# A change to a kernel

A Trainium2 kernel in raw Bass. Each change is traced through the code before it is run; then its result is given, and at the end why.

## The inputs

From the reference program:

~~~python
D_MODEL = 1024
BATCH = 1
SEQ = 512
DEPTH = 2
CTX_LEN = 256
GRID_W = 64
MIX_WIDTH = D_MODEL
GLA_HEADS = 4
GLA_DV = MIX_WIDTH // 2 // GLA_HEADS
GLA_DK = GLA_DV // 2
GLA_RANK = 16
GLA_TAU = 16.0
GLA_CHUNK = 64
GLA_K_W = GLA_HEADS * GLA_DK
GLA_V_W = GLA_HEADS * GLA_DV
FOURIER_GROUPS = 4
FOURIER_WIDTH = MIX_WIDTH // 4
CONV_GROUPS = 4
CONV_WIDTH = MIX_WIDTH - GLA_V_W - FOURIER_WIDTH
CONV_K = 3
FFN_HIDDEN = -(-8 * D_MODEL // (3 * 256)) * 256
RMS_EPS = 1e-6
N_MOD = 6
STATE_COLS = GLA_K_W + GLA_V_W + 2 * GLA_RANK
IN_COLS = STATE_COLS + GLA_K_W + GLA_V_W + FOURIER_WIDTH + 3 * CONV_WIDTH
STATE_SPLITS = [GLA_K_W, GLA_K_W + GLA_V_W, GLA_K_W + GLA_V_W + GLA_RANK]
kernel_name = "hybrid_gla_fourier_conv_dit_block"
_drawn_inputs = setup_inputs
def setup_inputs(seed: int = 0) -> dict:
    key = jax.random.key(seed)
    ks = jax.random.split(key, 24)
    f32 = jnp.float32
    D = D_MODEL
    def nrm(k, shape, scale):
        return jax.random.normal(k, shape, f32) * scale
    def gain(k, shape):
        return 1.0 + 0.05 * jax.random.normal(k, shape, f32)
    return {
        "x": nrm(ks[0], (BATCH, SEQ, D), 1.0),
        "c": nrm(ks[1], (BATCH, D), 1.0),
        "ctx": nrm(ks[2], (BATCH, CTX_LEN, D), 1.0),
        "c_ctx": nrm(ks[3], (D,), 1.0),
        "w_mod": nrm(ks[4], (DEPTH, D, N_MOD * D), 0.5 * D ** -0.5),
        "b_mod": nrm(ks[5], (DEPTH, N_MOD * D), 0.02),
        "g_mix_pre": gain(ks[6], (DEPTH, D)),
        "g_mix_post": gain(ks[7], (DEPTH, D)),
        "g_ffn_pre": gain(ks[8], (DEPTH, D)),
        "g_ffn_post": gain(ks[9], (DEPTH, D)),
        "w_in": nrm(ks[10], (DEPTH, D, IN_COLS), D ** -0.5),
        "w_dec_f": nrm(ks[11], (DEPTH, GLA_RANK, GLA_K_W), GLA_RANK ** -0.5),
        "b_dec_f": nrm(ks[12], (DEPTH, GLA_K_W), 0.1),
        "w_dec_b": nrm(ks[13], (DEPTH, GLA_RANK, GLA_K_W), GLA_RANK ** -0.5),
        "b_dec_b": nrm(ks[14], (DEPTH, GLA_K_W), 0.1),
        "gla_norm_w": gain(ks[15], (DEPTH, GLA_V_W)),
        "conv_w": nrm(ks[16], (DEPTH, CONV_K, CONV_WIDTH), CONV_K ** -0.5),
        "conv_b": nrm(ks[17], (DEPTH, CONV_WIDTH), 0.02),
        "w_out": nrm(ks[18], (DEPTH, MIX_WIDTH, D), MIX_WIDTH ** -0.5),
        "w_ffn_in": nrm(ks[19], (DEPTH, D, 2 * FFN_HIDDEN), D ** -0.5),
        "w_ffn_out": nrm(ks[20], (DEPTH, FFN_HIDDEN, D), FFN_HIDDEN ** -0.5),
    }
def setup_inputs(seed=0):
    import zlib
    import numpy as np
    out = dict(_drawn_inputs(seed))
    spreads = {}
    factors = {'ctx': 2.79,
     'c_ctx': 4.06,
     'g_mix_post': 3.214,
     'g_ffn_post': 3.18,
     'b_dec_f': 4.914,
     'b_dec_b': 4.862,
     'gla_norm_w': 5.357,
     'conv_b': 8.0}
    for name, (base, spread) in spreads.items():
        noise = np.random.default_rng([zlib.crc32(name.encode()), seed]).standard_normal(out[name].shape)
        drawn = base * np.exp(spread * noise) if base else spread * noise
        out[name] = __import__('jax').numpy.asarray(drawn.astype(out[name].dtype))
    for name, factor in factors.items():
        out[name] = (out[name] * factor).astype(out[name].dtype)
    return out
~~~

## The kernel

This version passes the check below. Parts that the changes do not touch are left out, as marked.

~~~python
from contextlib import ExitStack
import numpy as np
import concourse.bass as bass
from concourse import mybir
from concourse.alu_op_type import AluOpType as ALU
F32 = mybir.dt.float32
F32R = mybir.dt.float32r
I32 = mybir.dt.int32
ACT = mybir.ActivationFunctionType
P = 128
DEPTH, D, SEQ, CTX = 2, 1024, 512, 256
TOK = SEQ + CTX
KT = D // P
TT_ALL, TT_LAT = TOK // P, SEQ // P
HEADS, DK, DV, RANK, CHUNK = 4, 64, 128, 16, 64
HID = 2816 // P
BLOCKS = (8, 8, 6)
EPS = 1e-6
LN_SET = "natural_log_exp_and_others"
KW, VW, FW = HEADS * DK, HEADS * DV, 256
C_LR = KW + VW
C_Q = C_LR + 2 * RANK
C_R = C_Q + KW
C_F = C_R + VW
C_B, C_C, C_U = C_F + FW, C_F + 2 * FW, C_F + 3 * FW
W_IN = ([("lr", 0, C_LR)] + [("k", j, j * P) for j in range(2)] + [("v", j, KW + j * P) for j in range(4)]
        + [("r", j, C_R + j * P) for j in range(4)] + [("q", j, C_Q + j * P) for j in range(2)]
        + [("f", j, C_F + j * P) for j in range(2)] + [("c", j, C_C + j * P) for j in range(2)]
        + [("u", j, C_U + j * P) for j in range(2)] + [("b", j, C_B + j * P) for j in range(2)])
STATE_NAMES = ("lr", "k", "v")
STEPS = [(0, 4), (1, 5), (0, 5), (1, 4), (0, 0), (1, 3), (0, 1), (1, 2), (0, 2), (1, 1), (0, 3), (1, 0)]
MC = 66
FILLS = ((5, 5, 5, 5, 5, 5), (5, 5, 5, 3))
PB, PG, PCW, PCB, PGN, PCOLS = 0, 48, 80, 86, 88, 92
def tiles_of(L):
    return (4, 5, 0, 1, 2, 3) if L == 0 else (0, 1, 2, 3)
def fill_of(L, tt):
    sizes = FILLS[0] + FILLS[1]
    at = len(FILLS[0]) * L + tiles_of(L).index(tt)
    return sum(sizes[:at]), sizes[at]
def before_fill(L, tt):
    return (FILLS[0] + FILLS[1])[len(FILLS[0]) * L + tiles_of(L).index(tt) - 1]
def build_order():
    order = [("start", 0, 0, 8), ("sums", 0, 0), ("start", 0, 8, 8), ("prenorm", 0, 0)]
    mod = [16]
    def mods(L, n):
        if L == 0:
            if mod[0] > 16:
                order.append(("mturn", 0) + before[0])
            if mod[0] < 48:
                before[0] = (mod[0], n)
                order.append(("mod", 0, mod[0], n))
                mod[0] += n
    before = [None]
    for L in range(DEPTH):
        z, t, s, d = list(range(TT_ALL)), list(range(6)), list(range(12)), list(range(12))
        for x, (name, j, _) in enumerate(W_IN):
            order.append(("proj", L, x))
            mods(L, 2 if x < 11 else 1)
            if 1 <= x <= 3:
                order.append(("z", L, z.pop(0)))
                order.append(("z", L, z.pop(0)))
            if 4 <= x <= 8:
                order.append(("turn", L, t.pop(0)))
            if x == 4:
                order.append(("turn", L, t.pop(0)))
            if x >= 10:
                if s:
                    order.append(("suffix", L, s.pop(0)))
                if x >= 11 and d:
                    order.append(("dstate", L, d.pop(0)))
        while d:
            if s:
                order.append(("suffix", L, s.pop(0)))
            order.append(("dstate", L, d.pop(0)))
        tiles = tiles_of(L)
        for tt in tiles:
            order.append(("four", L, tt))
        mods(L, 0)
        for g in (0, 1):
            order.append(("gate", L, tiles[0], g))
        for s4 in range(5 if L == 0 else 4):
            order.append(("dft", L, s4))
        if L == 0:
            order.append(("modend", 0))
        for a, tt in enumerate(tiles):
            order.append(("score", L, tt))
            order.append(("fill", L, tt))
            if a + 1 < len(tiles):
                for g in (0, 1):
                    order.append(("gate", L, tiles[a + 1], g))
# ... lines 92 to 99 left out
        first = 0
# ... lines 101 to 108 left out
ORDER = build_order()
def chunks_of(e):
    kind, L = e[0], e[1]
    if kind == "start":
        return [("mod", L, m) for m in range(e[2], e[2] + e[3])]
    if kind == "fill":
        m, n = fill_of(L, e[2])
        return [("mod", 1, i) for i in range(m, m + n)]
    if kind == "mod":
        return [("mod", L, e[2] + j) for j in range(e[3])]
    if kind == "proj":
        return [("in", L, W_IN[e[2]][2])]
    if kind == "dft":
        return [("dft", e[2])]
    if kind == "wout":
        return [("out", L, m) for m in range(KT)]
    if kind == "ffn_in":
        out = []
        for p in range(e[3], e[3] + BLOCKS[e[2]]):
            out += [("fin", L, p), ("fin", L, HID + p)]
        return out
    if kind == "ffn_out":
        first = sum(BLOCKS[:e[2]])
        return [("fout", L, m, first, BLOCKS[e[2]]) for m in range(KT)]
    return []
def tokens(L, name=None):
    return TOK if L == 0 or name in STATE_NAMES else SEQ
def segments(T):
    return [(0, SEQ, 0)] + ([(SEQ, TOK, 1)] if T > SEQ else [])
def norm_tokens(e):
    return TOK if e[1] == 0 or (e[0] != "postnorm" and e[2] == 0) else SEQ
class Plan:
    def __init__(self):
        self.n0, self.full, self.before, self.evac, self.acc = {}, {}, {}, {}, {}
        n, used, kinds, copies, acc = 0, dict.fromkeys(("A0", "A1", "N0", "N1", "G0", "G1"), 0), {}, {}, 0
        g = 0
        for e in ORDER:
# ... lines 146 to 155 left out
            elif kind in ("z", "turn", "four"):
                if kind == "turn":
                    units = ["G0", "G1"]
                else:
                    units = [f"G{g % 2}"]
                    g += 1
            elif kind == "mod" and e[2] == 16:
                units = ["N0"]
            elif kind == "suffix":
                units = ["N1"]
            elif kind == "dstate":
                units = ["G0", "G1"]
            elif kind == "gate":
# ... lines 169 to 199 left out
                self.full[e] = kinds[fk]
        self.total = n
    @staticmethod
    def tile_turn(L, tt):
        return tiles_of(L).index(tt) % 2
PLAN = Plan()
N_MOD0 = 16
LOW_V = (0, 3, 5, 7)
RAW, RING = 2, 4
N_CHUNKS = PLAN.total
def bass_hybrid_block(nc: bass.Bass, stream, xT, pos_row, pos_col, cols, wdec, masks, mats, wide, x_keep, out):
    with ExitStack() as ctx:
        def sb(name, shape, dt=F32, stack=None):
            return (stack or ctx).enter_context(nc.sbuf_tensor(name, shape, dt))
        def sem(name):
            return ctx.enter_context(nc.semaphore(name))
# ... lines 216 to 228 left out
        eps = sb("eps", [P, 1])
# ... lines 230 to 237 left out
            raw0 = sb("raw0", [P, N_MOD0, 1024], stack=start)
# ... lines 239 to 245 left out
                rstd = sb("rstd", [P, TOK], stack=norm)
# ... lines 247 to 253 left out
        with mix:
# ... lines 255 to 259 left out
            S = sb("S", [P, 2, 12, 2, DV], stack=mix)
# ... lines 261 to 264 left out
                mrow = sb("mrow", [4, 2 * P], stack=early)
# ... lines 266 to 270 left out
            uF = vst
            cv = zs[:, :, :].rearrange("p a b -> p (a b)")[:, 0:TOK]
            with late:
                E = sb("E", [P, 2, 2, 3, 2, P], stack=late)
                Pm = sb("Pm", [P, 2, 2, 2, 2, P], stack=late)
                osq = sb("osq", [P, 4 * P], stack=late)
                frow = sb("frow", [4, 5 * P], stack=late)
                rb = sb("rb", [P, 2, 4, P], stack=late)
        def ps(name, n):
            return ctx.enter_context(nc.psum_tensor(name, [P, n], F32))
        A = [ps("A0", 1024), ps("A1", 1024)]
        N = ps("N", 1024)
        G = [ps("G0", 512), ps("G1", 512)]
        first_in = [sem(f"first_in{j}") for j in range(N_MOD0)]
        raw_in = [sem(f"raw_in{j}") for j in range(RAW)]
        hi_done, lo_done, chunk_used = sem("hi_done"), sem("lo_done"), sem("chunk_used")
        free = {u: sem(f"free_{u}") for u in ("A0", "A1", "N0", "N1", "G0", "G1")}
        full = {k: sem(f"full_{k}") for k in
                ("z", "turn", "suffix", "dstate", "four", "gate", "score", "o", "msq", "postnorm")}
        par_in, consts_in, x_in, wd_in = sem("par_in"), sem("consts_in"), sem("x_in"), sem("wd_in")
        x_kept, x_back, out_sent = sem("x_kept"), sem("x_back"), sem("out_sent")
        eps_set = sem("eps_set")
        c_ready, csil_ready, c4hi_ready = sem("c_ready"), sem("csil_ready"), sem("c4hi_ready")
# ... lines 294 to 300 left out
        ssq_ready, rstd_ready, xnew_ready, sq_ready, sq_used = (
            sem("ssq_ready"), sem("rstd_ready"), sem("xnew_ready"), sem("sq_ready"), sem("sq_used"))
        haff_ready, hhi_ready = sem("haff_ready"), sem("hhi_ready")
        hlo_ready_p, hlo_ready_v, yn_ready = sem("hlo_ready_p"), sem("hlo_ready_v"), sem("yn_ready")
        mod_read, coef_step, mrow_ready, mod_turned = sem("mod_read"), sem("coef_step"), sem("mrow_ready"), sem("mod_turned")
        sel_in, c4_zero = sem("sel_in"), sem("c4_zero")
        ghi_ready, g_ready = sem("ghi_ready"), sem("g_ready")
        dve_step, act_step = sem("dve_step"), sem("act_step")
        def col(L, at, n=1):
            return par[:, L * PCOLS + at:L * PCOLS + at + n]
        def turn(L, tt):
            return tiles_of(L).index(tt) % 2
        def nth(L, tt):
            return 6 * L + tiles_of(L).index(tt)
        def lo_wait(eng, n):
            eng.wait_ge(lo_done, n - N_MOD0 + 1)
        def read_out(eng, e):
            for u, before in PLAN.before[e]:
                eng.wait_ge(free[u], before + 1)
        def proj(L, name, j):
            return ("proj", L, [w[:2] for w in W_IN].index((name, j)))
        def pre_no(L, which):
            return 2 * L + which
        def h_wait(eng, q, k):
            behind = sum(v < k for v in LOW_V)
            if k in LOW_V:
                eng.wait_ge(hlo_ready_v, len(LOW_V) * q + behind + 1)
            else:
                eng.wait_ge(hlo_ready_p, (KT - len(LOW_V)) * q + k - behind + 1)
        def unit_of(e):
            u = PLAN.before[e][0][0]
            return G[int(u[1])][:, :]
        def o_at(b, h):
            pr, hp = divmod(h, 2)
            return A[b][:, hp * 512 + pr * P:hp * 512 + (pr + 1) * P]
        def o_all(b, mean):
            return A[b][:, :].rearrange("p (q m r) -> p q m r", q=2, m=2)[:, :, mean, :]
        def y_all(h, tt):
            return h[:, 0:4, tt * P:(tt + 1) * P].rearrange("p (r q) t -> p q r t", q=2)
        block = ctx.enter_context(nc.Block())
        @block.sync
        def _(sp):
            for n in range(N_MOD0 + RAW):
                if n < N_MOD0:
                    sp.dma_start(raw0[:, n, :], stream[n]).then_inc(first_in[n], 16)
                else:
                    sp.dma_start(raw[:, n % RAW, :], stream[n]).then_inc(raw_in[n % RAW], 16)
            first = N_MOD0 + RAW
            with sp.Fori(0, (N_CHUNKS - first) // RAW, 1) as i:
                for j in range(RAW):
                    sp.wait_ge(lo_done, RAW * i + (j + 1))
                    sp.dma_start(raw[:, j, :], stream[RAW * i + (first + j)]).then_inc(raw_in[j], 16)
            for n in range(N_CHUNKS - (N_CHUNKS - first) % RAW, N_CHUNKS):
                lo_wait(sp, n - RAW)
                sp.dma_start(raw[:, n % RAW, :], stream[n]).then_inc(raw_in[n % RAW], 16)
        @block.gpsimd
        def _(pool):
            done = [N_MOD0]
            def low(n, i=None):
                at = n - N_MOD0 + 1
                pool.wait_ge(hi_done, at if i is None else 4 * i + at)
                pool.tensor_tensor(w_lo[:, n % RING, :], raw[:, n % RAW, :], w_hi[:, n % RING, :].bitcast(F32),
                                   ALU.subtract).then_inc(lo_done, 1)
            def low_until(end):
                n, rounds = done[0], (end - done[0]) // 4
                if rounds > 1:
                    with pool.Fori(0, rounds, 1) as i:
                        for j in range(4):
                            low(n + j, i)
                    n += 4 * rounds
                for m in range(n, end):
                    low(m)
                done[0] = end
            for e in ORDER:
                if e[0] == "postnorm":
                    low_until(min(N_CHUNKS, PLAN.n0[e] + RING))
                    T, no = norm_tokens(e), 2 * e[1] + e[2]
                    pool.wait_ge(rstd_ready, 2 * no + 2)
                    for k in range(1, KT, 2):
                        pool.tensor_tensor(y[:, k, 0:T], y[:, k, 0:T], rstd[:, 0:T], ALU.mult).then_inc(yn_ready, 1)
                elif e[0] == "prenorm":
                    low_until(PLAN.n0[e] + RING)
                    T, q = norm_tokens(e), pre_no(e[1], e[2])
                    for k in range(KT):
                        if k not in LOW_V:
                            pool.wait_ge(hhi_ready, KT * q + k + 1)
                            pool.tensor_tensor(h_lo[:, k, 0:T], y[:, k, 0:T], h_hi[:, k, 0:T].bitcast(F32),
                                               ALU.subtract).then_inc(hlo_ready_p, 1)
            low_until(N_CHUNKS)
        @block.tensor
        def _(pe):
            def unit_free(e):
                for u, before in PLAN.before[e]:
                    if before:
                        pe.wait_ge(free[u], before)
            def split_matmul(dst, n, T, k, src, first, last):
                s, (hi, lo) = n % RING, src
                wh, wl = w_hi[:, s, k * P:(k + 1) * P], w_lo[:, s, k * P:(k + 1) * P]
                for a, b, p in ((wh, hi, 0), (wh, lo, 1), (wl, hi, 2)):
                    for t0, t1, _ in segments(T):
                        m = pe.matmul(dst[:, t0:t1], a, b[:, k, t0:t1], start=(first and p == 0), stop=(last and p == 2))
                return m
            def project(dst, n, T, src, K=KT, ready=None):
                for k in range(K):
                    if ready:
                        ready(k)
                    m = split_matmul(dst, n, T, k, src, k == 0, k == K - 1)
                m.then_inc(chunk_used, 1)
            def mod_matmul(dst, n):
                for k in range(KT):
                    for w in (w_hi, w_lo):
                        m = pe.matmul(dst, c4[:, k, :], w[:, n % RING, k * P:(k + 1) * P],
                                      start=(k == 0 and w is w_hi), stop=(k == KT - 1 and w is w_lo))
                m.then_inc(chunk_used, 1)
            def mod_turn(dst, rows, sums):
                for j in range(rows.shape[1] // P):
                    m = pe.matmul(dst[:, 2 * j:2 * j + 2], rows[:, j * P:(j + 1) * P], sums, start=True, stop=True)
                return m
            mrows = [0]
            def mod_turn_next(dst, src, n):
                mrows[0] += 1
                pe.wait_ge(mrow_ready, mrows[0])
                return mod_turn(dst, src[:, 0:n * P], sel[:, :])
            H = (h_hi, h_lo)
            for e in ORDER:
                kind, L = e[0], e[1]
                n0 = PLAN.n0[e]
                if kind == "start":
                    pe.wait_ge(csil_ready, 1)
                    for m in range(e[2], e[2] + e[3]):
                        pe.wait_ge(first_in[m], 16)
                        for k in range(KT):
                            mm = pe.matmul(A[m // 8][0:2, (m % 8) * P:(m % 8 + 1) * P], csil[:, k, :],
                                           raw0[:, m, k * P:(k + 1) * P], start=(k == 0), stop=(k == KT - 1))
                        mm.then_inc(chunk_used, 1)
                    if e[2] == 0:
                        pe.wait_ge(sel_in, 16)
                    h = e[2] // 8
                    pe.wait_ge(free[f"A{h}"], 1)
                    mod_turn(G[0][:, 2 * e[2]:2 * e[2] + 16], mrow0[:, h * 1024:(h + 1) * 1024],
                             sel[0:2, :]).then_inc(mod_turned, 1)
                elif kind == "mod":
                    if e[2] == 16:
                        pe.wait_ge(c_ready, 1)
                        unit_free(e)
                    for j in range(e[3]):
                        lo_wait(pe, n0 + j)
                        mod_matmul(N[0:MC, 256 + j * P:256 + (j + 1) * P], n0 + j)
                elif kind == "mturn":
                    mm = mod_turn_next(N[:, 2 * e[2]:2 * (e[2] + e[3])], mrow, e[3])
                    if e[2] + e[3] == 48:
                        mm.then_inc(mod_turned, 1)
                elif kind == "fill":
                    b = turn(L, e[2])
                    unit_free(("o", L, e[2]))
                    m, n = fill_of(L, e[2])
                    if e[2] != tiles_of(L)[0]:
# ... lines 458 to 461 left out
                elif kind == "coef":
                    pe.wait_ge(free["N0"], PLAN.before[("score", L, tiles_of(L)[-1])][0][1] + 1)
                    mod_turn_next(N[:, 0:2 * FILLS[L][-1]], frow, FILLS[L][-1]).then_inc(mod_turned, 1)
                elif kind == "proj":
                    name, j, _ = W_IN[e[2]]
                    unit_free(e)
                    lo_wait(pe, n0)
                    ready = (lambda k: h_wait(pe, pre_no(L, 0), k)) if e[2] == 0 else None
                    project(A[PLAN.acc[e]], n0, tokens(L, name), H, ready=ready)
                elif kind == "z":
# ... lines 472 to 478 left out
                elif kind == "turn":
# ... lines 480 to 483 left out
                    for tt in range(TT_ALL):
                        m = pe.transpose(G[tt // 4][:, (tt % 4) * P:(tt % 4 + 1) * P], src[:, tt * P:(tt + 1) * P], ident[:, :])
                    m.then_inc(full["turn"], 1)
                elif kind == "suffix":
                    g, tt = STEPS[e[2]]
# ... lines 489 to 588 left out
                elif kind == "wout":
                    T = tokens(L)
# ... lines 591 to 606 left out
                elif kind == "ffn_out":
                    T = tokens(L)
                    last = 1 + HID * L + sum(BLOCKS[:e[2] + 1])
                    pe.wait_ge(g_ready, last - 1)
                    def ready(k):
                        if k == BLOCKS[e[2]] - 1:
                            pe.wait_ge(g_ready, last)
                    with pe.Fori(0, KT // 4, 1) as i:
                        for j in range(4):
                            pe.wait_ge(lo_done, 4 * i + (n0 + j - N_MOD0 + 1))
                            pe.wait_ge(free[f"A{j % 2}"], 2 * i + (PLAN.acc[e][j % 2] + j // 2))
                            project(A[j % 2], n0 + j, T, (g_hi, g_lo), K=BLOCKS[e[2]], ready=ready)
# ... lines 619 to 634 left out
        def _(act):
            steps = [0]
            def link(ins):
                steps[0] += 1
                ins.then_inc(act_step, 1)
                act.wait_ge(act_step, steps[0])
            def high(n, i=None, per=4):
                if n >= N_CHUNKS:
                    return
                r = 16 * ((n - N_MOD0) // RAW + 1)
                act.wait_ge(raw_in[n % RAW], r if i is None else (16 * per // RAW) * i + r)
                src = raw[:, n % RAW, :]
                if n >= N_MOD0 + RING:
                    act.wait_ge(chunk_used, n - RING + 1 if i is None else per * i + (n - RING + 1))
                act.activation(w_hi[:, n % RING, :], src, ACT.Copy).then_inc(hi_done, 1)
            def normalise(e, T, dst, parts, eps_col):
                for (a, b, u) in parts:
                    act.activation(dst[:, a:b], N[:, a:b], ACT.Ln, bias=eps_col).then_inc(free[u], 1)
                read_out(act, e)
                return act.activation(dst[:, 0:T], dst[:, 0:T], ACT.Exp, scale=-0.5)
            act.dma_start(par[:, :], cols).then_inc(par_in, 16)
            for k in range(0, KT, 4):
                act.dma_start(x[:, k:k + 4, :], xT[:, k:k + 4, :]).then_inc(x_in, 16)
            act.dma_start(posr[:, :, :], pos_row).then_inc(x_in, 16)
            act.dma_start(posc[:, :, :], pos_col).then_inc(x_in, 16)
            for dst, src in ((mask, masks), (mat, mats), (chan, wide[:, 0:256]), (one_d, wide[:, 256:384]),
                             (one_v, wide[:, 384:512]), (ident, wide[:, 512:640])):
                act.dma_start(dst[:], src).then_inc(consts_in, 16)
            act.dma_start(wd[:, :], wdec[:, 0, :]).then_inc(wd_in, 16)
# ... lines 664 to 668 left out
            act.wait_ge(c4_zero, 1)
            act.activation(c4[:, :, 0:2], csil[:, :, :], ACT.Copy).then_inc(c4hi_ready, 1)
            act.preload_act_table_set(LN_SET)
            act.wait_ge(eps_set, 1)
            for e in ORDER:
                kind, L = e[0], e[1]
                n0, nc_ = PLAN.n0[e], len(chunks_of(e))
                if kind == "start":
                    h = e[2] // 8
                    act.wait_ge(chunk_used, n0 + nc_)
                    act.activation(mrow0[:, h * 1024:(h + 1) * 1024], A[h][0:2, :], ACT.Copy).then_inc(free[f"A{h}"], 1)
                elif kind == "mod" or kind == "fill":
                    for j in range(nc_ - 1):
                        high(n0 + j + RING)
                    act.wait_ge(chunk_used, n0 + nc_)
                    rows = N[0:4, 256:256 + nc_ * P] if kind == "mod" else A[turn(L, e[2])][0:4, 0:nc_ * P]
                    act.activation((mrow if kind == "mod" else frow)[:, 0:nc_ * P], rows, ACT.Copy).then_inc(mrow_ready, 1)
                    high(n0 + nc_ - 1 + RING)
                elif kind == "proj":
                    name, j, _ = W_IN[e[2]]
                    T = tokens(L, name)
                    high(n0 + RING)
                    if e[2] == 0:
                        if L:
# ... lines 693 to 696 left out
                    src = A[PLAN.acc[e]]
                    act.wait_ge(chunk_used, n0 + 1)
                    if name == "v" and j >= 2:
                        act.wait_ge(full["turn"], 6 * L + j + 1)
                    dst = {"lr": lrT[0:32, 0:T], "k": kT[:, j % 2, 0:T], "v": vst[:, j % 2, 0:T], "q": qT[:, j % 2, 0:T],
                           "f": uF[:, j % 2, 0:T], "c": cgz[:, j % 2, 0:T], "b": bg[:, j % 2, 0:T], "r": r_s[:, j, 0:T]}[name]
# ... lines 703 to 716 left out
                elif kind == "turn":
                    j = e[2]
                    act.wait_ge(full["turn"], PLAN.full[e])
                    dst = ktok[:, :, j * P:(j + 1) * P] if j < 2 else vtok[:, :, (j - 2) * P:(j - 1) * P]
                    for half, (a, b) in enumerate(((0, 4), (4, 6))):
# ... lines 722 to 729 left out
                elif kind == "four":
                    tt = e[2]
                    act.wait_ge(full["four"], PLAN.full[e])
                    ab = h_hi[:, 0:4, :].rearrange("p a b -> p (a b)")
                    act.activation(ab[:, tt * 512:(tt + 1) * 512], unit_of(e), ACT.Copy).then_inc(ab_hi, 1)
                elif kind == "dft":
                    high(n0 + RING)
                    if e[2] == 0:
                        for j in range(2):
                            act.wait_ge(conv_f, 2 * L + j + 1)
                            act.activation(h_hi[:, 6 + j, 0:tokens(L)], bg[:, j, 0:tokens(L)], ACT.Copy).then_inc(conv_hi, 1)
                    if e[2] == (3 if L else 4):
                        act.wait_ge(chunk_used, n0 + 1)
                        for ch in range(2):
                            act.activation(h_hi[:, 4 + ch, 0:tokens(L)], A[ch][:, 0:tokens(L)], ACT.Copy).then_inc(four_hi, 1)
                elif kind == "gate":
                    tt, g = e[2], e[3]
# ... lines 747 to 754 left out
                    act.activation(E[:, b, g, 0, :, :], src[:, :, 1, :], ACT.Exp)
                    act.activation(E[:, b, g, 1, :, :], src[:, :, 1, :], ACT.Exp, scale=-1.0)
                    m = act.activation(E[:, b, g, 2, :, :], src[:, :, 0, :], ACT.Exp)
                    m.then_inc(free[f"G{g}"], 1)
                elif kind == "o":
                    b = turn(L, e[2])
                    act.wait_ge(full["o"], PLAN.full[e])
                    if tiles_of(L).index(e[2]) >= 1:
                        act.wait_ge(full["msq"], nth(L, e[2]))
                    act.activation(osq[:, :].rearrange("p (q r) -> p q r", q=2), o_all(b, 0), ACT.Square).then_inc(osq_ready, 1)
                elif kind == "msq":
                    b = turn(L, e[2])
                    q = nth(L, e[2])
# ... lines 768 to 770 left out
                    flat = rb[:, b, :, :].rearrange("p (q r) t -> p q (r t)", q=2)
                    link(act.activation(flat, o_all(b, 1), ACT.Ln, bias=eps[:, 0:1]))
                    act.activation(flat, flat, ACT.Exp, scale=-0.5).then_inc(orstd_ready, 1)
                    act.wait_ge(yg_ready, q + 1)
                    act.activation(y_all(h_hi, e[2]), rb[:, b, :, :].rearrange("p (q r) t -> p q r t", q=2), ACT.Copy).then_inc(yhi_ready, 1)
                elif kind == "wout":
                    act.wait_ge(mod_turned, 4 + L)
                    act.wait_ge(ylo_ready, 6 * L + len(tiles_of(L)))
                    for k in range(0, KT, 4):
                        act.dma_start(x[:, k:k + 4, :], x_keep[:, k:k + 4, :]).then_inc(x_back, 16)
                    with act.Fori(0, KT // 4, 1) as i:
                        for j in range(4):
                            high(n0 + j + RING, i)
                elif kind == "ffn_in":
# ... lines 785 to 788 left out
                    with act.Fori(0, nb // 2, 1) as i:
                        for q in range(2):
                            c = n0 + 2 * q
                            high(c + RING, i)
                            act.wait_ge(chunk_used, 4 * i + (c + 1))
                            act.wait_ge(g_ready, 2 * i + (p0 + q + 1))
                            act.activation(sil[:, 0:T], A[0][:, 0:T], ACT.Silu).then_inc(free["A0"], 1)
                            high(c + 1 + RING, i)
                            act.wait_ge(free["A1"], 2 * i + (PLAN.acc[e][1] + q + 1))
                            act.activation(g_hi[:, bass.ds(2 * i + q, 1), 0:T], sqb[:, 0:1, 0:T], ACT.Copy).then_inc(ghi_ready, 1)
                elif kind == "ffn_out":
                    if n0 + KT + RING > N_CHUNKS:
# ... lines 801 to 806 left out
                elif kind == "postnorm":
                    T = norm_tokens(e)
                    act.preload_act_table_set(LN_SET)
                    act.wait_ge(full["postnorm"], PLAN.full[e])
                    parts = [(t0, t1, f"N{v}") for t0, t1, v in segments(T)]
                    normalise(e, T, rstd, parts, eps[:, 0:1]).then_inc(rstd_ready, 1)
                    if L == 1 and e[2] == 1:
                        for k in range(KT):
                            act.wait_ge(xnew_ready, KT * (pre_no(L, 1) + 1) + k + 1)
                            act.dma_start(out[:, k, :], x[:, k, 0:SEQ]).then_inc(out_sent, 16)
                        act.wait_ge(out_sent, 16 * KT)
                elif kind == "sums":
                    T = norm_tokens(e)
# ... lines 820 to 822 left out
                        if KT * q + k >= 2:
                            act.wait_ge(sq_used, KT * q + k - 1)
                        act.activation(sqb[:, k % 2, 0:T], x[:, k, 0:T], ACT.Square).then_inc(sq_ready, 1)
                    if e[2] == 0:
                        for k in range(0, KT, 4):
                            act.dma_start(x_keep[:, k:k + 4, :], x[:, k:k + 4, :]).then_inc(x_kept, 16)
                    act.wait_ge(sq_used, KT * (q + 1))
                    parts = [(t0, t1, f"N{v}") for t0, t1, v in segments(T)]
                    normalise(e, T, rstd, parts, eps[:, 0:1]).then_inc(rstd_ready, 1)
                    if e[1] == 0 and e[2] == 0:
                        for j in range(RING):
                            high(N_MOD0 + j)
                elif kind == "prenorm":
                    q = pre_no(L, e[2])
                    for k in range(KT):
                        act.wait_ge(haff_ready, KT * q + k + 1)
                        T = norm_tokens(e)
                        dst = h_hi if k in LOW_V else y
                        for t0, t1, v in segments(T):
                            m = act.activation(dst[:, k, t0:t1], y[:, k, t0:t1], ACT.Identity,
                                               bias=coef[:, L, 3 * e[2], k, v:v + 1])
                        if k not in LOW_V:
                            link(m)
# ... lines 846 to 848 left out
        def _(dve):
            steps = [0]
            def link(ins):
                steps[0] += 1
                ins.then_inc(dve_step, 1)
                dve.wait_ge(dve_step, steps[0])
            dve.memset(eps[:, :], EPS).then_inc(eps_set, 1)
            dve.memset(c4[:, :, :].bitcast(F32), 0.0).then_inc(c4_zero, 1)
            dve.memset(coef[:, 0, 0, 0, :], 0.0).then_inc(g_ready, 1)
            dve.wait_ge(c4hi_ready, 1)
            dve.tensor_tensor(c4[:, :, 2:4], csil[:, :, :], c4[:, :, 0:2].bitcast(F32), ALU.subtract).then_inc(c_ready, 1)
            def gather(L, a, b, src):
                src = src.rearrange("p (m v) -> p m v", v=2)
                for v in range(2):
                    m = dve.tensor_tensor(modT[:, a:b, v], src[:, :, v], col(L, PB + a, b - a), ALU.add)
                return m
            fills_before = sum(e[0] == "mod" for e in ORDER)
            def coefficients(L, a, b):
                for w in range(a // KT, b // KT):
                    src = modT[:, w * KT:(w + 1) * KT, :]
                    for v in range(2):
                        if w % 3 == 0:
                            m = dve.tensor_copy(coef[:, L, w, :, v], src[:, :, v])
                        else:
                            gain = col(L, PG + KT * {1: 0, 2: 1, 4: 2, 5: 3}[w], KT)
                            m = dve.scalar_tensor_tensor(coef[:, L, w, :, v], src[:, :, v], 1.0 if w % 3 == 1 else 0.0,
                                                         gain, ALU.add, ALU.mult)
                m.then_inc(coef_step, 1)
            for e in ORDER:
                kind, L = e[0], e[1]
                n0 = PLAN.n0[e]
                if kind == "start" and e[2] == 0:
                    dve.wait_ge(x_in, 64)
                    for k in range(KT):
                        p = posr[:, k, :].rearrange("p (r c) -> p r c", c=1).to_broadcast([P, 8, 64]) if k < 4 else \
# ... lines 884 to 886 left out
                elif kind == "start":
                    dve.wait_ge(mod_turned, 2)
                    gather(0, 0, 16, G[0][:, 0:32]).then_inc(free["G0"], 1)
                    dve.wait_ge(free["G0"], 1)
                    coefficients(0, 0, 16)
                    dve.wait_ge(coef_step, 1)
                elif kind == "modend":
                    dve.wait_ge(mod_turned, 3)
                    gather(0, 16, 48, N[:, 32:96]).then_inc(free["N0"], 1)
                    dve.wait_ge(free["N0"], PLAN.before[("mod", 0, 16, 2)][0][1] + 1)
                    coefficients(0, 16, 48)
                    dve.wait_ge(coef_step, 2)
                elif kind == "fill":
                    m, n = fill_of(L, e[2])
                    dve.wait_ge(mrow_ready, fills_before + nth(L, e[2]) + 1)
                    if e[2] != tiles_of(L)[0]:
                        p = before_fill(L, e[2])
                        gather(1, m - p, m, A[turn(L, e[2])][:, 896:896 + 2 * p]).then_inc(mod_read, 1)
                elif kind == "coef":
                    m, n = fill_of(L, tiles_of(L)[-1])
                    dve.wait_ge(mod_turned, 4 + L)
                    gather(1, m, m + n, N[:, 0:2 * n]).then_inc(mod_read, 1)
                    dve.wait_ge(mod_read, 6 * L + len(tiles_of(L)))
                    coefficients(1, *((24, 48) if L else (0, 24)))
                    dve.wait_ge(coef_step, 3 + L)
                elif kind == "proj":
                    name, j, _ = W_IN[e[2]]
                    T = tokens(L, name)
# ... lines 915 to 919 left out
                    if name == "u":
                        read_out(dve, proj(L, "c", j))
                        dve.wait_ge(chunk_used, n0 + 1)
                        m = dve.tensor_tensor(cgz[:, j, 0:T], cgz[:, j, 0:T], A[PLAN.acc[e]][:, 0:T], ALU.mult)
                        m.then_inc(free[f"A{PLAN.acc[e]}"], 1)
# ... lines 925 to 935 left out
                elif kind == "z":
# ... lines 937 to 942 left out
                    m = dve.scalar_tensor_tensor(ls[:, tt, :], unit_of(e), 0.0, zs[:, b, :], ALU.min, ALU.subtract)
                    m.then_inc(free[PLAN.before[e][0][0]], 1)
                elif kind == "suffix":
                    g, tt = STEPS[e[2]]
# ... lines 947 to 976 left out
                elif kind == "dft":
                    T = tokens(L)
# ... lines 979 to 1026 left out
                elif kind in ("wout", "ffn_out"):
                    T = tokens(L)
# ... lines 1029 to 1064 left out
                elif kind == "postnorm":
                    T = norm_tokens(e)
# ... lines 1067 to 1079 left out
                elif kind == "prenorm":
                    T = norm_tokens(e)
                    q = pre_no(L, e[2])
                    dve.wait_ge(rstd_ready, 2 * q + 1)
                    def low(k):
                        dve.wait_ge(hhi_ready, KT * q + k + 1)
                        for t0, t1, v in segments(T):
                            m = dve.scalar_tensor_tensor(h_lo[:, k, t0:t1], y[:, k, t0:t1], coef[:, L, 3 * e[2], k, v:v + 1],
                                                         h_hi[:, k, t0:t1].bitcast(F32), ALU.add, ALU.subtract)
                        m.then_inc(hlo_ready_v, 1)
# ... lines 1090 to 1104 left out
    def tile(w, k0, K, m):
        return w[k0 * P:(k0 + K) * P, m:m + P].reshape(K, P, -1).transpose(1, 0, 2)
# ... lines 1107 to 1123 left out
def constants():
# ... lines 1125 to 1128 left out
    before, after = same & (s_ <= t_), same & (s_ >= t_)
# ... lines 1130 to 1139 left out
    wide = np.concatenate([chan, np.full((P, P), 1.0 / D), np.full((P, P), 1.0 / DV), np.eye(P),
                           np.tile(np.eye(2), (64, 1))], 1)
    rows = SEQ // 64
    row, c = np.repeat(np.arange(rows, dtype=np.float32), 64), np.tile(np.arange(64, dtype=np.float32), rows)
# ... lines 1144 to 1148 left out
def feature_major(a):
    return np.ascontiguousarray(a.T.reshape(-1, P, a.shape[0]).transpose(1, 0, 2))
def kernel(**inputs):
# ... lines 1152 to 1159 left out
    for L in range(DEPTH):
# ... lines 1161 to 1164 left out
    for L in range(DEPTH):
# ... lines 1166 to 1180 left out
    args = [nc.dram_tensor(k, v.shape, _mybir.dt.from_np(v.dtype), kind="ExternalInput").ap() for k, v in arrays.items()]
    args.append(nc.dram_tensor("x_keep", (P, KT, TOK), F32, kind="Internal").ap())
    args.append(nc.dram_tensor("out_0_dram", (P, KT, SEQ), F32, kind="ExternalOutput").ap())
# ... lines 1184 to 1188 left out
~~~

## The check

Each version is built for the chip and then run in the instruction-level simulator with its race detector on. The run must end, and the outputs must be finite and agree with the reference within bounds. A version can fail by a data race, a semaphore race, a deadlock, NaN or inf, wrong values, a read of memory that it has not written, or a refusal by the build. The simulator fills memory that was never written with NaN and refuses most reads of bytes that still belong to an earlier tile.

## Change 1, to the kernel above

~~~diff
--- before.py
+++ after.py
@@ -30,33 +30,36 @@
 STATE_NAMES = ("lr", "k", "v")
 STEPS = [(0, 4), (1, 5), (0, 5), (1, 4), (0, 0), (1, 3), (0, 1), (1, 2), (0, 2), (1, 1), (0, 3), (1, 0)]
 MC = 66
-FILLS = ((5, 5, 5, 5, 5, 5), (5, 5, 5, 3))
+FILLS = ((4, 4, 4, 4, 4, 4), (4, 4, 4, 4))
+MOD_BETWEEN = ((16, 48), (24, 32))
 PB, PG, PCW, PCB, PGN, PCOLS = 0, 48, 80, 86, 88, 92
 def tiles_of(L):
     return (4, 5, 0, 1, 2, 3) if L == 0 else (0, 1, 2, 3)
 def fill_of(L, tt):
     sizes = FILLS[0] + FILLS[1]
     at = len(FILLS[0]) * L + tiles_of(L).index(tt)
-    return sum(sizes[:at]), sizes[at]
+    return sum(sizes[:at]) + (8 if L else 0), sizes[at]
 def before_fill(L, tt):
     return (FILLS[0] + FILLS[1])[len(FILLS[0]) * L + tiles_of(L).index(tt) - 1]
 def build_order():
-    order = [("start", 0, 0, 8), ("sums", 0, 0), ("start", 0, 8, 8), ("prenorm", 0, 0)]
-    mod = [16]
+    order = [("sums", 0, 0), ("start", 0, 0, 8), ("start", 0, 8, 8), ("prenorm", 0, 0)]
+    mod, before = [0], [None]
     def mods(L, n):
-        if L == 0:
-            if mod[0] > 16:
-                order.append(("mturn", 0) + before[0])
-            if mod[0] < 48:
-                before[0] = (mod[0], n)
-                order.append(("mod", 0, mod[0], n))
-                mod[0] += n
-    before = [None]
+        first, end = MOD_BETWEEN[L]
+        if before[0]:
+            order.append(("mturn", L) + before[0])
+            before[0] = None
+        if mod[0] < end:
+            before[0] = (mod[0], n)
+            order.append(("mod", L, mod[0], n))
+            mod[0] += n
     for L in range(DEPTH):
         z, t, s, d = list(range(TT_ALL)), list(range(6)), list(range(12)), list(range(12))
+        mod[0] = MOD_BETWEEN[L][0]
         for x, (name, j, _) in enumerate(W_IN):
             order.append(("proj", L, x))
-            mods(L, 2 if x < 11 else 1)
+            if L == 0 or x >= 9:
+                mods(L, 2 if L == 0 and x < 11 or L == 1 and x < 13 else 1)
             if 1 <= x <= 3:
                 order.append(("z", L, z.pop(0)))
                 order.append(("z", L, z.pop(0)))
@@ -69,6 +72,7 @@
                     order.append(("suffix", L, s.pop(0)))
                 if x >= 11 and d:
                     order.append(("dstate", L, d.pop(0)))
+        mods(L, 0)
         while d:
             if s:
                 order.append(("suffix", L, s.pop(0)))
@@ -76,13 +80,11 @@
         tiles = tiles_of(L)
         for tt in tiles:
             order.append(("four", L, tt))
-        mods(L, 0)
         for g in (0, 1):
             order.append(("gate", L, tiles[0], g))
         for s4 in range(5 if L == 0 else 4):
             order.append(("dft", L, s4))
-        if L == 0:
-            order.append(("modend", 0))
+        order.append(("modend", L))
         for a, tt in enumerate(tiles):
             order.append(("score", L, tt))
             order.append(("fill", L, tt))
@@ -159,7 +161,7 @@
                 else:
                     units = [f"G{g % 2}"]
                     g += 1
-            elif kind == "mod" and e[2] == 16:
+            elif kind == "mod" and e[2] == MOD_BETWEEN[L][0]:
                 units = ["N0"]
             elif kind == "suffix":
                 units = ["N1"]
@@ -203,6 +205,7 @@
     def tile_turn(L, tt):
         return tiles_of(L).index(tt) % 2
 PLAN = Plan()
+ROWS = {e: i + 1 for i, e in enumerate(x for x in ORDER if x[0] in ("mod", "fill"))}
 N_MOD0 = 16
 LOW_V = (0, 3, 5, 7)
 RAW, RING = 2, 4
@@ -274,7 +277,7 @@
                 E = sb("E", [P, 2, 2, 3, 2, P], stack=late)
                 Pm = sb("Pm", [P, 2, 2, 2, 2, P], stack=late)
                 osq = sb("osq", [P, 4 * P], stack=late)
-                frow = sb("frow", [4, 5 * P], stack=late)
+                frow = sb("frow", [4, 4 * P], stack=late)
                 rb = sb("rb", [P, 2, 4, P], stack=late)
         def ps(name, n):
             return ctx.enter_context(nc.psum_tensor(name, [P, n], F32))
@@ -340,6 +343,8 @@
         block = ctx.enter_context(nc.Block())
         @block.sync
         def _(sp):
+            for k in range(0, KT, 4):
+                sp.dma_start(x[:, k:k + 4, :], xT[:, k:k + 4, :]).then_inc(x_in, 16)
             for n in range(N_MOD0 + RAW):
                 if n < N_MOD0:
                     sp.dma_start(raw0[:, n, :], stream[n]).then_inc(first_in[n], 16)
@@ -440,15 +445,14 @@
                     mod_turn(G[0][:, 2 * e[2]:2 * e[2] + 16], mrow0[:, h * 1024:(h + 1) * 1024],
                              sel[0:2, :]).then_inc(mod_turned, 1)
                 elif kind == "mod":
-                    if e[2] == 16:
-                        pe.wait_ge(c_ready, 1)
-                        unit_free(e)
+                    pe.wait_ge(c_ready, 1)
+                    unit_free(e)
                     for j in range(e[3]):
                         lo_wait(pe, n0 + j)
                         mod_matmul(N[0:MC, 256 + j * P:256 + (j + 1) * P], n0 + j)
                 elif kind == "mturn":
                     mm = mod_turn_next(N[:, 2 * e[2]:2 * (e[2] + e[3])], mrow, e[3])
-                    if e[2] + e[3] == 48:
+                    if e[2] + e[3] == MOD_BETWEEN[L][1]:
                         mm.then_inc(mod_turned, 1)
                 elif kind == "fill":
                     b = turn(L, e[2])
@@ -653,8 +657,6 @@
                 read_out(act, e)
                 return act.activation(dst[:, 0:T], dst[:, 0:T], ACT.Exp, scale=-0.5)
             act.dma_start(par[:, :], cols).then_inc(par_in, 16)
-            for k in range(0, KT, 4):
-                act.dma_start(x[:, k:k + 4, :], xT[:, k:k + 4, :]).then_inc(x_in, 16)
             act.dma_start(posr[:, :, :], pos_row).then_inc(x_in, 16)
             act.dma_start(posc[:, :, :], pos_col).then_inc(x_in, 16)
             for dst, src in ((mask, masks), (mat, mats), (chan, wide[:, 0:256]), (one_d, wide[:, 256:384]),
@@ -674,16 +676,20 @@
                 kind, L = e[0], e[1]
                 n0, nc_ = PLAN.n0[e], len(chunks_of(e))
                 if kind == "start":
+                    if e[2]:
+                        for j in range(RING):
+                            high(N_MOD0 + j)
                     h = e[2] // 8
                     act.wait_ge(chunk_used, n0 + nc_)
                     act.activation(mrow0[:, h * 1024:(h + 1) * 1024], A[h][0:2, :], ACT.Copy).then_inc(free[f"A{h}"], 1)
-                elif kind == "mod" or kind == "fill":
-                    for j in range(nc_ - 1):
+                elif kind == "mod":
+                    act.wait_ge(chunk_used, n0 + nc_)
+                    act.activation(mrow[:, 0:nc_ * P], N[0:4, 256:256 + nc_ * P], ACT.Copy).then_inc(mrow_ready, 1)
+                    for j in range(nc_):
                         high(n0 + j + RING)
+                elif kind == "fill":
                     act.wait_ge(chunk_used, n0 + nc_)
-                    rows = N[0:4, 256:256 + nc_ * P] if kind == "mod" else A[turn(L, e[2])][0:4, 0:nc_ * P]
-                    act.activation((mrow if kind == "mod" else frow)[:, 0:nc_ * P], rows, ACT.Copy).then_inc(mrow_ready, 1)
-                    high(n0 + nc_ - 1 + RING)
+                    act.activation(frow[:, 0:nc_ * P], A[turn(L, e[2])][0:4, 0:nc_ * P], ACT.Copy).then_inc(mrow_ready, 1)
                 elif kind == "proj":
                     name, j, _ = W_IN[e[2]]
                     T = tokens(L, name)
@@ -758,6 +764,9 @@
                     m.then_inc(free[f"G{g}"], 1)
                 elif kind == "o":
                     b = turn(L, e[2])
+                    f = ("fill", L, e[2])
+                    for j in range(len(chunks_of(f))):
+                        high(PLAN.n0[f] + j + RING)
                     act.wait_ge(full["o"], PLAN.full[e])
                     if tiles_of(L).index(e[2]) >= 1:
                         act.wait_ge(full["msq"], nth(L, e[2]))
@@ -774,7 +783,7 @@
                     act.wait_ge(yg_ready, q + 1)
                     act.activation(y_all(h_hi, e[2]), rb[:, b, :, :].rearrange("p (q r) t -> p q r t", q=2), ACT.Copy).then_inc(yhi_ready, 1)
                 elif kind == "wout":
-                    act.wait_ge(mod_turned, 4 + L)
+                    act.wait_ge(mod_turned, 4 + 2 * L)
                     act.wait_ge(ylo_ready, 6 * L + len(tiles_of(L)))
                     for k in range(0, KT, 4):
                         act.dma_start(x[:, k:k + 4, :], x_keep[:, k:k + 4, :]).then_inc(x_back, 16)
@@ -826,17 +835,13 @@
                     if e[2] == 0:
                         for k in range(0, KT, 4):
                             act.dma_start(x_keep[:, k:k + 4, :], x[:, k:k + 4, :]).then_inc(x_kept, 16)
+                elif kind == "prenorm":
+                    T, q = norm_tokens(e), pre_no(L, e[2])
                     act.wait_ge(sq_used, KT * (q + 1))
                     parts = [(t0, t1, f"N{v}") for t0, t1, v in segments(T)]
-                    normalise(e, T, rstd, parts, eps[:, 0:1]).then_inc(rstd_ready, 1)
-                    if e[1] == 0 and e[2] == 0:
-                        for j in range(RING):
-                            high(N_MOD0 + j)
-                elif kind == "prenorm":
-                    q = pre_no(L, e[2])
+                    normalise(("sums",) + e[1:], T, rstd, parts, eps[:, 0:1]).then_inc(rstd_ready, 1)
                     for k in range(KT):
                         act.wait_ge(haff_ready, KT * q + k + 1)
-                        T = norm_tokens(e)
                         dst = h_hi if k in LOW_V else y
                         for t0, t1, v in segments(T):
                             m = act.activation(dst[:, k, t0:t1], y[:, k, t0:t1], ACT.Identity,
@@ -862,7 +867,6 @@
                 for v in range(2):
                     m = dve.tensor_tensor(modT[:, a:b, v], src[:, :, v], col(L, PB + a, b - a), ALU.add)
                 return m
-            fills_before = sum(e[0] == "mod" for e in ORDER)
             def coefficients(L, a, b):
                 for w in range(a // KT, b // KT):
                     src = modT[:, w * KT:(w + 1) * KT, :]
@@ -891,20 +895,22 @@
                     coefficients(0, 0, 16)
                     dve.wait_ge(coef_step, 1)
                 elif kind == "modend":
-                    dve.wait_ge(mod_turned, 3)
-                    gather(0, 16, 48, N[:, 32:96]).then_inc(free["N0"], 1)
-                    dve.wait_ge(free["N0"], PLAN.before[("mod", 0, 16, 2)][0][1] + 1)
-                    coefficients(0, 16, 48)
-                    dve.wait_ge(coef_step, 2)
+                    dve.wait_ge(mod_turned, 3 + 2 * L)
+                    a, b = MOD_BETWEEN[L]
+                    gather(L, a, b, N[:, 2 * a:2 * b]).then_inc(free["N0"], 1)
+                    dve.wait_ge(free["N0"], PLAN.before[("mod", L, a, 2)][0][1] + 1)
+                    if L == 0:
+                        coefficients(0, 16, 48)
+                        dve.wait_ge(coef_step, 2)
                 elif kind == "fill":
                     m, n = fill_of(L, e[2])
-                    dve.wait_ge(mrow_ready, fills_before + nth(L, e[2]) + 1)
+                    dve.wait_ge(mrow_ready, ROWS[e])
                     if e[2] != tiles_of(L)[0]:
                         p = before_fill(L, e[2])
                         gather(1, m - p, m, A[turn(L, e[2])][:, 896:896 + 2 * p]).then_inc(mod_read, 1)
                 elif kind == "coef":
                     m, n = fill_of(L, tiles_of(L)[-1])
-                    dve.wait_ge(mod_turned, 4 + L)
+                    dve.wait_ge(mod_turned, 4 + 2 * L)
                     gather(1, m, m + n, N[:, 0:2 * n]).then_inc(mod_read, 1)
                     dve.wait_ge(mod_read, 6 * L + len(tiles_of(L)))
                     coefficients(1, *((24, 48) if L else (0, 24)))
~~~

### Trace

1. Hunks in order. `FILLS` becomes ten fills of 4 chunks, `MOD_BETWEEN` adds layer-1 columns 24 to 31 as `mod` events, and `fill_of` adds 8 for L=1. `build_order` puts `sums` first, adds layer-1 mods from x=9, turns the last mod row before `dstate`/`four`, and emits `modend` for both layers. Plan gives N0 to each layer's first mod. `ROWS` numbers the `mrow_ready` increments. `frow` shrinks to 4*P. The x loads move to sync. PE calls `unit_free(e)` on all mods. ACT moves `high` calls (start 8, mod, fill to `o`), and moves `normalise` from sums to prenorm. DVE changes its `mod_turned` and `mrow_ready` counts.

2. Are all layer-1 columns produced once? `fill_of` gives 0,4,8,12,16,20 for L=0, through 23. For L=1 it gives 24+8=32,36,40,44, through 47. Mods run 24..31 as 24,26,28,30 at x=9,10,11,12. Every column is covered once, and the total chunk number is unchanged. `coefficients(1,0,24)` needs 0..23, and `(24,48)` needs the modend gather plus the fills. The cover is complete.

3. Mod and mturn pairing. `W_IN` has 21 entries. L=0: x=0..10 adds 22 (16 to 38), and x=11..20 adds 10 (to 48). The last mturn comes from `mods(L, 0)`, with `before[0]` then None. L=1: `mod[0]=24`, four mods reach 32, and x=13 appends the last mturn; later calls add nothing. The keys `("mod",0,16,2)` and `("mod",1,24,2)` both exist.

4. Do the semaphore counts agree? `mod_turned`: starts give 1 and 2, the L0 last mturn 3, coef 4, the L1 last mturn (30+2==32) 5, and coef 6. The waits are 2, `3 + 2 * L` = 3 and 5, and `4 + 2 * L` = 4 and 6. `coef_step`: 1, 2, 3, then 4, since modend L1 makes no coefficients; `3 + L` matches. `mod_read`: 5+1=6, then 3+1 gives 10; the wait is 6 and 10.

5. `mrow_ready`: ACT increments once per mod or fill in ORDER, and `ROWS` counts the same list. The first L0 fill is 22, the last 27, L1 mods are 28..31, and the first L1 fill is 32. PE's `mrows` counts turns. Each row is turned once, in order, with coef turning the last fill row 27, so the next mturn waits for 28. These match.

6. N bank 0 in layer 1. The mod rows use columns 256..511, all inside the first bank of N, and turns write columns 48..63. Mod k+1 follows mturn k on PE, and mturn k waits for ACT's copy, so there is no PE write during the read. The skill's PSUM page says `first_mm` clears the bits of the whole bank in the quadrants written. Each mod group is complete before a turn starts and data bytes stay, so the columns survive. Suffix uses unit N1, the other bank pair half. DVE's gather waits for the last mturn and increments `free["N0"]` once, matching the one unit in Plan. The coef wait recomputes its count from PLAN.

7. `unit_free(e)` is now called on mods that own no unit. Does it read a missing or wrong entry? `unit_free` iterates `PLAN.before[e]`; the default branch of Plan is partly left out. The printed branch gives N0 only to the first, and nothing printed gives the others a unit. Undecided by the print, with no printed sign of a fault.

8. Chunk ring at the fills. A fill now takes 4 chunks, equal to `RING`. First fill n0..n0+3: the preceding dft events issued `high(n0+RING)` for their own chunks, reaching n0+3. In `o`, `high(PLAN.n0[f]+j+RING)` waits `chunk_used` n0+j+1, which the fill's matmuls give. The next fill then has its four. The last `o` readies wout's first four, and wout's loop goes on with n0+j+4. This needs o(t) before fill(t+1) in ORDER. Those lines are partly left out; the PE fill takes the units of `("o", L, tt)`, and `o` of a later tile waits for the previous `msq`, which suits a per-tile order. Under that order there is no cycle and `hi_done` stays in chunk order.

9. ACT mod: it waits `chunk_used` n0+nc before the highs. With nc at most 2, PE already has n0 and n0+1 from the ring, so PE does not need these highs first.

10. `frow` and `mrow` storage. 4*P holds four row blocks, and coef reads `FILLS[L][-1]` = 4. `mrow` is in `early`; the last L0 turn moved earlier, and L1 turns finish before the first gate on PE. ACT's `E` write follows PE's later gate work, so the overlay of `late` stays ordered. At L1, x=9, ACT's copy follows `chunk_used`, well after the previous ffn reads.

11. Start phase. Does ACT in sums wait on something DVE cannot give? DVE waits `c4hi_ready`, issued by ACT before the loop, then `x_in` 64. Four DMAs of 16 still feed that, two on sync and two on ACT, and only the full total is accepted. PE takes the sums, then start. ACT's start 0 copy gives `free["A0"]` 1. No cycle appears.

12. ACT start 8: `high(18)` waits `raw_in[0]` 32. Sync needs `lo_done` 1, which Pool gives in `low_until(20)` at its first event after `hi_done` 1. Pool waits for nothing else there, so this proceeds, and the chunk matmuls of PE's start 8 are independent.

13. The squares now run before ACT's `chunk_used` 8. Could `sqb` overlie `raw0` rows 0..7, still being loaded or read? The allocation of `sqb` is left out. The print shows that the old squares and `rstd` write already ran before `chunk_used` 16, so `raw0` was live during them. That does not prove rows 0..7 are clear, and a fault cannot be read from the print.

14. `normalise` in prenorm: `("sums",)+e[1:]` names the same event, T is equal by `norm_tokens`, and `sq_used` KT*(q+1) is kept. `rstd_ready` order stays sums (2q+1), then postnorm (2q+2). DVE and Pool wait in prenorm or later, so no earlier waiter is starved. Moved later, the write of `rstd` meets no new reader.

15. Weighing: every printed count closes. The riskiest new access is ACT's early `sqb` square beside `raw0`, which hidden allocations decide; next is the `high` moved to `o`, closed by `chunk_used` n-RING+1 and the order fill then `o`. A pass is forecast, with a race in the start overlay as the main doubt.

Verdict before the run: it passes the check (chance of passing: 80 in 100).

### Result

The version passed the check.

## Why change 1 passed

A near version failed with a data race:

~~~text
RaceCondition: Single-core race (core 0)
WRITE(rstd) without proper synchronization with prior op WRITE(raw0) that updates first_in6 to 16, but this WRITE only waited on first_in6 >= 0. The prior op is SDMA packets on HWDGE queue of SP (qSPDynamicHW) engines 0,1,2,3,4,5,6,7,8,9,10,11,12,13,14,15 (#8 on engine 0).
Prior Instruction I-60 :  SP DMACopy out=[dt.float32@raw0_set+6144:[[16384, 128], [1, 1024]]] in=[dt.float32@stream_set+786432:[[1024, 128], [1, 1024]]] queue=qSPDynamicHW mode=Copy oob_is_err=True cce_op=AluOpType.bypass single_packet=False ant_dge_precooked=True  update:S[first_in6]+=16
[cut]
~~~

From that version to this one:

~~~diff
--- before.py
+++ after.py
@@ -677,4 +677,7 @@
                 n0, nc_ = PLAN.n0[e], len(chunks_of(e))
                 if kind == "start":
+                    if e[2]:
+                        for j in range(RING):
+                            high(N_MOD0 + j)
                     h = e[2] // 8
                     act.wait_ge(chunk_used, n0 + nc_)
@@ -833,15 +836,11 @@
                         for k in range(0, KT, 4):
                             act.dma_start(x_keep[:, k:k + 4, :], x[:, k:k + 4, :]).then_inc(x_kept, 16)
+                elif kind == "prenorm":
+                    T, q = norm_tokens(e), pre_no(L, e[2])
                     act.wait_ge(sq_used, KT * (q + 1))
                     parts = [(t0, t1, f"N{v}") for t0, t1, v in segments(T)]
-                    normalise(e, T, rstd, parts, eps[:, 0:1]).then_inc(rstd_ready, 1)
-                    if e[1] == 0 and e[2] == 0:
-                        for j in range(RING):
-                            high(N_MOD0 + j)
-                elif kind == "prenorm":
-                    q = pre_no(L, e[2])
+                    normalise(("sums",) + e[1:], T, rstd, parts, eps[:, 0:1]).then_inc(rstd_ready, 1)
                     for k in range(KT):
                         act.wait_ge(haff_ready, KT * q + k + 1)
-                        T = norm_tokens(e)
                         dst = h_hi if k in LOW_V else y
                         for t0, t1, v in segments(T):
~~~

The dangerous spot is the start phase. The new order puts `("sums", 0, 0)` before both `start` events. `rstd`, in the `norm` stack, shares bytes with `raw0`, in the `start` stack; the message shows this by naming row 6 (`first_in6`).

In the passing kernel, ACT's `act.wait_ge(chunk_used, n0 + nc_)` at `start` 0 stood before `normalise` in `sums`. It meant 8 chunks used, each after PE's `pe.wait_ge(first_in[m], 16)`. Rows 0 to 7 were therefore loaded and read before `rstd` was written.

The near version had the new order but left `normalise` in `sums`, ahead of any `chunk_used` wait. Its `WRITE(rstd)` "only waited on first_in6 >= 0" while the SP queue's DMA into `raw0` could still be landing. The rule from the message is that a write into bytes that a DMA of the SP queue wrote needs a wait, by its own engine or passed on through another engine, that shows that DMA complete.

This version moves `normalise` to `prenorm`, which follows `start` 8 on ACT, whose wait is for `chunk_used` 16. All 16 rows have then been loaded and read. The four `high` calls moved to `start` 8 come before that wait, with their own `raw_in` waits. `rstd_ready` still counts 2q+1, and its printed waiters in layer 0 sit in `prenorm` or later.

On a chip. No chip run of this version is shown, and a pass in the simulator leaves that open.

The trace in hindsight. The forecast was right, but for an incomplete cause. Step 13 raised the `raw0` overlay yet feared `sqb` and left it open, and step 14 treated the move of `normalise` only as harmless ("meets no new reader"). The decisive line, `chunk_used` 16 before the `rstd` write, was never named. Recounts hold: 21 and 4 mod rows, fills 22 to 27, `mod_turned` 3, 4, 5, 6, `mod_read` 6 and 10. Steps 7, 8 and 13 rested on left-out lines; step 10's remark on earlier ffn reads was a guess. The pass settles in the simulator the doubts on `unit_free`, the order of `fill` and `o`, and the early squares.

To carry over. When an event is moved ahead of others in a shared order, list the waits its engine used to pass first, and check that each write into bytes overlaying a load buffer still follows a wait covering those loads.
